# A change to a kernel

A Trainium2 kernel in Tile. Each change is traced through the code before it is run; then its result is given, and at the end why.

## The inputs

From the reference program:

~~~python
D_MODEL = 1024
BATCH = 1
SEQ = 512
DEPTH = 1
D_MIX = D_MODEL
HEAD_DIM = 64
D_RWKV = D_MIX // 2
D_NSA = D_MIX - D_RWKV
RWKV_HEADS = D_RWKV // HEAD_DIM
NSA_Q_HEADS = D_NSA // HEAD_DIM
NSA_KV_HEADS = 2
NSA_GROUP = NSA_Q_HEADS // NSA_KV_HEADS
D_KV = NSA_KV_HEADS * HEAD_DIM
LORA_W = 64
LORA_A = 64
LORA_G = 128
RWKV_SIZES = (D_RWKV, D_RWKV, D_RWKV, LORA_W, LORA_A, LORA_G)
N_RWKV_COLS = sum(RWKV_SIZES)
CMP_BLOCK = 32
CMP_STRIDE = 16
CMP_HIDDEN = 256
SEL_BLOCK = 64
SEL_TOPK = 16
WINDOW = 512
Q_BLOCK = 128
NSA_SIZES = (D_NSA, D_KV, D_KV, D_KV, D_KV, D_KV, D_KV, 3 * NSA_Q_HEADS)
N_NSA_COLS = sum(NSA_SIZES)
N_IN = N_RWKV_COLS + N_NSA_COLS
D_FF = -(-8 * D_MODEL // (3 * 256)) * 256
NORM_EPS = 1e-6
GN_EPS = 64e-5
NEG = -1e30
BIG = 1e30
kernel_name = 'hybrid_rwkv7_nsa_block'
~~~

The reference program's inputs, by name, type and shape:

~~~text
x: float32 [1, 512, 1024]
norm1_g: float32 [1, 1024]
w_in: float32 [1, 1024, 3096]
mu_shift: float32 [1, 1792]
rwkv_w0: float32 [1, 512]
rwkv_w2: float32 [1, 64, 512]
rwkv_a0: float32 [1, 512]
rwkv_a2: float32 [1, 64, 512]
rwkv_g2: float32 [1, 128, 512]
rwkv_k_k: float32 [1, 512]
rwkv_k_a: float32 [1, 512]
rwkv_r_k: float32 [1, 8, 64]
rwkv_lnx_w: float32 [1, 512]
rwkv_lnx_b: float32 [1, 512]
nsa_pe_k: float32 [1, 32, 64]
nsa_pe_v: float32 [1, 32, 64]
nsa_cmp_k_w1: float32 [1, 2048, 256]
nsa_cmp_k_w2: float32 [1, 256, 64]
nsa_cmp_v_w1: float32 [1, 2048, 256]
nsa_cmp_v_w2: float32 [1, 256, 64]
w_out: float32 [1, 1024, 1024]
norm2_g: float32 [1, 1024]
ffn_w_gate: float32 [1, 1024, 2816]
ffn_w_up: float32 [1, 1024, 2816]
ffn_w_down: float32 [1, 2816, 1024]
norm_f_g: float32 [1024]
~~~

## The kernel

This version passes the check below. Parts that the changes do not touch are left out, as marked.

~~~python
import math
from contextlib import ExitStack
import numpy as np
import heapq
import sys
import concourse.bass as bass
import concourse.tile as tile
from concourse import mybir
from concourse._compat import with_exitstack
F32 = mybir.dt.float32
F32R = mybir.dt.float32r
AF = mybir.ActivationFunctionType
OP = mybir.AluOpType
AX = mybir.AxisListType
GROUP = 880
# ... lines 16 to 21 stand in the diff
ENG = ("PE", "ACT", "DVE", "POOL", "SP")
TABLE = {"Sqrt": 1, "Silu": 2, "Exp": 3, "Tanh": 3}
LAT_OUT = {"PE": 197, "ACT": 145, "DVE": 128, "POOL": 90, "SP": 920}
def free_n(ap):
    n = 1
    for s, c in list(ap.ap)[1:]:
# ... lines 28 to 34 stand in the diff
    def __getattr__(self, m):
        f = getattr(self.real, m)
        def call(*a, **k):
            self.rec.add(self.eng, m, f, a, k)
        return call
def is_ap(x):
    return hasattr(x, "ap") and hasattr(x, "tensor")
class Rec:
    def __init__(self, nc):
# ... lines 44 to 46 left out
        self.scalar = Proxy(self, "ACT", nc.scalar)
        self.gpsimd = Proxy(self, "POOL", nc.gpsimd)
        self.tensor = Proxy(self, "PE", nc.tensor)
        self.sync = Proxy(self, "SP", nc.sync)
        self.glue = False
        self.claim = None
# ... lines 53 to 58 stand in the diff
        if eng == "SP" or m == "dma_start":
            n = free_n(a[0]) * a[0].ap[0][1]
            parts = a[0].ap[0][1]
            return 728 * n / 65536 * (2 if parts <= 64 or k.get("accum_op") is not None else 1)
        o = a[0]
        n = free_n(o)
        if eng == "PE":
            if m == "transpose":
                return n / 2.4 * 2 + 2.5
# ... lines 68 to 79 stand in the diff
            n = max(n, nin)
            if m == "reciprocal": return 70 + n * 6.25
# ... lines 82 to 93 stand in the diff
        shape = list(t.shape)
        sp = str(getattr(t, "_space", ""))
        if bass.MemoryType.DRAM in sp or not hasattr(t, "tag"):
            if not hasattr(t, "tag"):
                return None
            n = int(np.prod(shape))
            idx = ap.offset + sum(np.arange(c).reshape((-1,) + (1,) * (len(ap.ap) - 1 - j)) * s for j, (s, c) in enumerate(ap.ap))
            m = np.zeros(n, bool); m[np.asarray(idx).ravel()] = True
            return name, 0, 4, m
        row = int(np.prod(shape[1:]))
        p0, off = divmod(ap.offset, row)
        pd = next((j for j, (s, c) in enumerate(ap.ap) if s >= row), 0)
        pn = ap.ap[pd][1]
        q0, q1 = p0 // 32, (p0 + pn + 31) // 32
        if bass.MemoryType.PSUM in sp:
            return name, q0, q1, np.ones(1, bool)
        idx = np.zeros((1,), int) + off
        for s, c in [x for j, x in enumerate(ap.ap) if j != pd]:
            idx = (idx[:, None] + np.arange(c)[None, :] * s).ravel() if s else idx
# ... lines 113 to 119 stand in the diff
            sub = self.subarrays(a)
            free = not any(x & sub for x, _ in run) and bool(run)
            if free:
                top = max(z for _, z in run)
# ... lines 124 to 132 stand in the diff
                o.rowf = (w + self.cols(a, m, c) * self.share(a)) / o.cols
                self.deps(o, a, k)
                self.run = run + [(sub, c)] if free else [(sub, c)]
                return
            self.run = [(sub, c)]
        o = Op()
        o.i = len(self.ops); o.eng = eng; o.calls = [(f, a, k)]; o.a = a; o.k = k
        o.out = a[0].tensor.name
# ... lines 141 to 146 stand in the diff
        while fr.f_code.co_name in ("mm", "mm3", "call", "alt", "copy", "scaled", "plus", "minus", "times", "affine", "split", "weights", "load_raw"): fr = fr.f_back
        o.line = (fr.f_code.co_name, fr.f_lineno)
        o.table = 0
        if eng == "ACT" and m == "activation":
            fn = a[2] if len(a) > 2 else k["func"]
            o.table = TABLE.get(str(fn).split(".")[-1], 0)
        o.pred = {}; o.succ = []; o.tiles = []; o.alts = None
        o.port = {eng: self.locks(eng, m, a, k)}
        o.ps = set()
        self.deps(o, a, k)
        self.ops.append(o)
    def alt(self, *forms):
# ... lines 159 to 162 left out
        o.alts = {}
        for e, m, a, k in forms:
            o.port[e] = self.locks(e, m, a, k)
            o.alts[e] = ([(getattr(real[e].real, m), a, k)], self.cost(e, m, a, k))
    def locks(self, eng, m, a, k):
        n = sum(is_ap(x) and bass.MemoryType.PSUM not in str(x.space) for x in list(a[1:]) + [v for q, v in k.items() if q != "accum_out"] if is_ap(x) and free_n(x) > 1)
        if eng == "DVE":
            two = m in ("tensor_copy", "tensor_scalar") and bass.MemoryType.PSUM not in str(a[0].space)
            return n >= (1 if two else 2)
        return eng == "POOL" and m != "dma_start" and n > 0
    def subarrays(self, a):
        o = a[0]
        def span(ap):
            row = int(np.prod(list(ap.tensor.shape)[1:]))
# ... lines 177 to 183 stand in the diff
        n = free_n(a[0])
        return n * (2 if m == "transpose" else 1 if a[2].dtype == F32R else 4)
    def deps(self, o, a, k):
        eng = o.eng
        outs = [a[0]] + ([k["accum_out"]] if k.get("accum_out") is not None else [])
        ins = [x for x in list(a[1:]) + [v for q, v in k.items() if q != "accum_out"] if is_ap(x)]
        if self.claim is not None:
            name = self.claim.tensor.name
            T = self.t.setdefault(name, dict(t=self.claim.tensor, acc=[], first=o.i, n=0, ops=set()))
            T["ops"].add(o.i)
            if name not in o.tiles: o.tiles.append(name)
        for wr, aps in ((False, ins), (True, outs)):
            for ap in aps:
                rg = self.regions(ap)
                if rg is None: continue
                name, q0, q1, msk = rg
                if bass.MemoryType.PSUM in str(ap.space): o.ps.add(name)
                if name not in self.t:
                    self.t[name] = dict(t=ap.tensor, acc=[], first=o.i, n=0, ops=set())
                T = self.t[name]
                T["ops"].add(o.i)
                keep = []
                for (j, w, a0, a1, mk) in T["acc"]:
                    hit = a0 < q1 and q0 < a1 and (w or wr) and (mk & msk).any() and j != o.i
                    if hit:
                        o.pred[j] = 0
# ... lines 210 to 213 left out
                T["acc"] = keep
                if name not in [x for x in o.tiles]:
                    o.tiles.append(name)
    def schedule(self):
        ops = self.ops
        for o in ops:
            o.succ = []
            if o.alts:
                o.eng = next(iter(o.alts))
                o.calls, o.cost = o.alts[o.eng]
        for o in ops:
            for j in o.pred: ops[j].succ.append(o.i)
        pr = [0.0] * len(ops)
        for o in reversed(ops):
            c = o.cost + (2000 if o.eng == "SP" or o.name == "dma_start" else 0)
            pr[o.i] = c + max((pr[s] + (LAT_OUT[o.eng] if ops[s].eng != o.eng or o.eng != "PE" else 0) for s in o.succ), default=0)
        for o in ops: o.prio = pr[o.i] if o.i < self.ordered else -o.i if o.i < self.tail or o.eng == "PE" else pr[o.i] - self.tail - 1e6
        for o in ops[:self.first]: o.prio = 1e12 - o.i
        mid = ops[self.first:self.ordered] + [o for o in ops[self.tail:] if o.eng != "PE"]
        num = {}
        for o in mid: num[o.line[0]] = num.get(o.line[0], 0) + 1
        seen = {}
        for o in mid:
            k = o.line[0]
            n = seen[k] = seen.get(k, -1) + 1
            o.prio += self.bias.get(k, 0) + self.bias.get((k, n * 4 // num[k]), 0)
        tags = {}
        left = {}
        for name, T in self.t.items():
            t = T["t"]
            left[name] = len(T["ops"])
            b = t.tag_meta.bufs or 1
            g = tags.setdefault(t.tag, dict(bufs=b, fifo=[], free=[(0.0)] * b, ptr=0, id=t.tag))
            g["fifo"].append((T["first"], len(g["fifo"]), name))
# ... lines 248 to 250 left out
        for g in tags.values():
            g["fifo"].sort()
            for i, (_, _, n) in enumerate(g["fifo"]):
# ... lines 254 to 256 left out
        npred = [len(o.pred) for o in ops]
        ready = [0.0] * len(ops)
        cand = {e: set() for e in ENG}
        for o in ops:
            if not npred[o.i]:
                for e in o.alts or (o.eng,): cand[e].add(o.i)
        efree = {e: 0.0 for e in ENG}
        dma_free = 0.0
        port = 0.0
# ... lines 266 to 272 stand in the diff
            rem = o.cost
            t = s
            while rem > 1e-6:
                n = int(t // TICK)
                f = 1.0 if cnt.get(n - 1, 0) >= THR else 2.0
                step = min(rem * f, (n + 1) * TICK - t + 1e-6)
                cnt[n] = cnt.get(n, 0) + w * (step / f) / o.cost
                rem -= step / f
                t += step
            return t
        while len(order) < len(ops):
            best = None
            for e in ENG:
                if not cand[e]: continue
                pick = None
                ef = efree[e]
                lag = False
                if e == "PE":
# ... lines 291 to 297 stand in the diff
                    ahead = {}
                    for n in o.tiles:
                        if n not in alloced:
                            g = tagof[n]
                            x = ahead.get(g["id"], 0)
                            skip = 0
                            if fifo_i[n] != g["ptr"] + x:
# ... lines 305 to 307 left out
                                skip = sum(z not in alloced for _, _, z in g["fifo"][g["ptr"]:fifo_i[n]]) - x
# ... lines 309 to 317 left out
                    for n in o.ps:
# ... lines 319 to 321 left out
                    if PORT and o.port.get(e): s = max(s, port)
                    if o.alts:
                        f = s + o.alts[e][1]
                        if any(max(efree[x], est, port if PORT and o.port.get(x) else 0) + c[1] < f for x, c in o.alts.items() if x != e):
                            continue
                    if e == "ACT" and o.table and o.table != table: s2 = s + 1283
                    else: s2 = s
                    look = self.look.get(o.line[0], 0)
                    key = (max(s2 - look, ef) if look and s2 == s else s2 if s > ef or s2 > s else ef, -o.prio, i)
                    if lag and o.cols * o.rowf < 1.5 * o.cost:
                        key = (key[0] + lag, key[1], i)
# ... lines 333 to 338 stand in the diff
            o = ops[i]
            for x in o.alts or (e,): cand[x].discard(i)
            if o.alts:
                o.eng = e
                o.calls, o.cost = o.alts[e]
            o.start = s
            for n in o.tiles:
                if n not in alloced:
                    g = tagof[n]
                    heapq.heappop(g["free"])
                    alloced.add(n)
                    while g["ptr"] < len(g["fifo"]) and g["fifo"][g["ptr"]][2] in alloced: g["ptr"] += 1
            if e == "ACT" and o.table and o.table != table:
                s += 1283; table = o.table
            if e == "SP" or o.name == "dma_start":
                efree[e] = s + (450 if e == "SP" else 1000)
                ds = max(s + 1300, dma_free)
# ... lines 356 to 362 stand in the diff
            order.append(i)
            for n in o.tiles:
                left[n] -= 1
                tend[n] = max(tend.get(n, 0), o.end + LAT_OUT[e])
                if left[n] == 0:
                    heapq.heappush(tagof[n]["free"], tend[n])
            for j in o.succ:
                ready[j] = max(ready[j], o.end + (0 if e == "PE" == ops[j].eng else LAT_OUT[e]))
                npred[j] -= 1
                if npred[j] == 0:
                    for x in ops[j].alts or (ops[j].eng,): cand[x].add(j)
        self.order = order
        self.total = max(o.end for o in ops)
        return self.order
    def replay(self):
        for i in self.order:
            o = self.ops[i]
            for f, a, k in o.calls:
                f(*a, **k)
P = 128
T = 512
# ... lines 384 to 386 left out
NF = DFF // P
NH = 8
HD = 64
NHP = 4
C = 64
NC = T // C
NEPS = 1e-6
GEPS = 64e-5
NEG = -1e30
# ... lines 396 to 405 left out
C_BASE = 640
C_CB = 1152
C_ANY = 1280
C_QSC = 1281
C_NSL = 1285
# ... lines 411 to 414 left out
NCONST = 1462
# ... lines 416 to 432 left out
BIAS = {
# ... lines 434 to 447 left out
    'keys_split': (-326909, 32718, -53706, -48444, -215104),
# ... lines 449 to 466 left out
LOOK = {'head_spread': 300, 'norm_a': 300, 'out_w': 60, 'proj_plain': 300, 'parted': 130, 'blocks': 200, 'out_mm': 300, 'group_norm': 60, 'compress': 200, 'att_v': 130, 'keys_split': 300, 'shifted': 60, 'head_sums': 200, 'proj_tok': 130, 'chain': 60, 'solve': 60, 'added': 200, 'finish': 200}
def make_consts():
# ... lines 469 to 480 left out
    j = np.arange(T)[None, :]
    c[:, C_BASE:C_BASE + T] = np.where(j <= q, j - q, NEG)
    e = 16 * np.arange(32) + 31
    for qt in range(4):
        tt = p[:, None] + qt * P
        c[:, C_CB + 32 * qt:C_CB + 32 * qt + 32] = np.where(
            (e[None, :] <= tt) & (np.arange(32)[None, :] < 31), e[None, :] - tt, NEG)
# ... lines 488 to 491 left out
    for h in range(NH):
        c[:, C_NSL + h] = -(2.0 ** -(h + 1))
# ... lines 494 to 501 left out
def block_kernel(ctx, tc, xT, xtok, wfm, wtm, vecs, lora, g2w, w1k, w1v, w2k, w2v,
                 wout, wg, wu, wd, gfb, consts, out, dbg=None):
    nc = Rec(tc.nc)
    V, S, G, PE, SY = nc.vector, nc.scalar, nc.gpsimd, nc.tensor, nc.sync
    def mm(o, l, r, start=True, stop=True, glue=False):
        nc.glue = glue
        PE.matmul(o, l, r, start=start, stop=stop)
        nc.glue = False
    def mm3(o, ahi, alo, bhi, blo, first, last):
        mm(o, ahi, bhi, start=first, stop=False)
        mm(o, alo, bhi, start=False, stop=False)
        mm(o, ahi, blo, start=False, stop=last)
    def copy(o, i):
        nc.alt(("ACT", "activation", (o, i, AF.Copy), {}), ("DVE", "tensor_copy", (o, i), {}))
    def scaled(o, i, z):
        nc.alt(("DVE", "tensor_scalar", (o, i, z, None), dict(op0=OP.mult)),
               ("ACT", "activation", (o, i, AF.Copy), dict(scale=z)))
    def plus(o, a, b):
        nc.alt(("DVE", "tensor_tensor", (o, a, b), dict(op=OP.add)),
               ("POOL", "tensor_tensor", (o, a, b), dict(op=OP.add)))
    def minus(o, a, b):
        nc.alt(("DVE", "tensor_tensor", (o, a, b), dict(op=OP.subtract)),
               ("POOL", "tensor_tensor", (o, a, b), dict(op=OP.subtract)))
# ... lines 525 to 531 left out
        if dbg is not None and name in dbg:
            SY.dma_start(dbg[name], ap)
    def rows(par):
        return slice(par * HD, (par + 1) * HD)
    cp = ctx.enter_context(tc.tile_pool(name="cp", bufs=1))
    wp = ctx.enter_context(tc.tile_pool(name="wp", bufs=1))
    ps = ctx.enter_context(tc.tile_pool(name="ps", bufs=2, space=bass.MemoryType.PSUM))
# ... lines 539 to 541 left out
    cst = cp.tile([P, NCONST], F32, name="cst")
# ... lines 543 to 548 left out
    def s2(name, shape=(T,), dt=F32):
        return tp.tile([P] + list(shape), dt, name=name, tag="s2", bufs=N_S2)
    def sx(name, shape=(T,), dt=F32):
        return tp.tile([P] + list(shape), dt, name=name, tag="s2", bufs=N_S2)
    def s4(name, shape, dt=F32):
        return tp.tile([P] + list(shape), dt, name=name, tag="s4", bufs=N_S4)
    nbank = [0]
    def bank(tag, bufs):
        nbank[0] += 1
        return ps.tile([P, 512], F32, name=f"b{nbank[0]}", tag=tag, bufs=bufs)
    def bmm():
        return bank("mm", 2)
    def brw():
        return bank("rw", 3)
    def bat():
        return bank("at", 2)
    def load_raw(src, n, name):
        raw = tp.tile([P, n], F32, name=f"{name}w", tag="s2", bufs=N_S2)
# ... lines 567 to 570 left out
            hi = tp.tile([P, n], F32R, name=f"{name}h", tag="s2", bufs=N_S2)
            lo = tp.tile([P, n], F32R, name=f"{name}l", tag="s2", bufs=N_S2)
# ... lines 573 to 599 left out
        S.activation(hi, xr, AF.Copy, scale=vcol(V_G1 + k))
# ... lines 601 to 603 left out
    nc.first = len(nc.ops)
# ... lines 605 to 660 left out
        V.tensor_tensor(cur, o, R, op=OP.mult)
# ... lines 662 to 682 left out
        S.activation(inv, b, AF.Sqrt, bias=bias, scale=scale)
# ... lines 684 to 704 left out
    def lora_split(pwa):
        res = []
        for z in range(2):
            r, ro = rows(z), rows(1 - z)
# ... lines 709 to 719 left out
    def prep_a(hp, kinv, pwa):
        hs = slice(hp * P, (hp + 1) * P)
# ... lines 722 to 732 left out
        S.activation(wf, o, AF.Tanh, bias=hv[:, hp:hp + 1], scale=0.5)
        D1 = s2(f"D{hp}", (NC, C))
        for sign, src, dst in ((-1, kk, D1), (1, ta, kk)):
            S.activation(src, wf, AF.Exp, bias=epst[:, 2 + (sign + 1) // 2:3 + (sign + 1) // 2],
                         scale=sign * 0.5 * math.exp(-0.5))
# ... lines 738 to 745 left out
        S.activation(ta, oa, AF.Tanh, bias=hv[:, 4 + hp:5 + hp], scale=0.5)
        S.activation(kf, ta, AF.Identity, bias=hv[:, 12 + hp:13 + hp], scale=hv[:, 8 + hp:9 + hp])
# ... lines 748 to 751 left out
        V.scalar_tensor_tensor(ta, ta, 1.0, kk, op0=OP.add, op1=OP.mult)
# ... lines 753 to 760 left out
    def prep_b(hp):
# ... lines 762 to 765 left out
        for c4 in range(2):
            os_ = [brw(), brw()]
# ... lines 768 to 789 left out
    def solve():
# ... lines 791 to 801 left out
        for s in range(31):
# ... lines 803 to 807 left out
            if s % SOLVE_STEP == SOLVE_STEP - 1:
                yield
# ... lines 810 to 812 left out
        SY.dma_start(tscr[0], TS)
        SY.dma_start(tscr[1], TT)
        for par in range(2):
            d0 = par * 64
            SY.dma_start(T1[par * HD:par * HD + 32], tscr[0, d0:d0 + 32].rearrange("(h c) t j -> t h c j", c=NC))
            for b in range(2):
                p0 = par * HD + b * 32
                d0 = (par * 2 + b) * 32
                SY.dma_start(NMQ[par][p0:p0 + 32, :, :, b * 32:b * 32 + 32],
                             tscr[1, d0:d0 + 32].rearrange("(h c) s t -> s h c t", c=NC))
        yield T1, TS.rearrange("p (h c) j -> p h c j", c=NC)
    def offdiag(T1, Bs):
        for hh in range(2):
            o = brw()
            for u in range(16):
                hp, c = hh * 2 + u // NC, u % NC
                for par in range(2):
                    r0 = par * HD
                    mm(o[r0 + 32:r0 + 64, u * 32:(u + 1) * 32], NMQ[par][r0:r0 + 32, hp, c, 32:64], T1[r0:r0 + 32, hp, c, :])
            for par in range(2):
                r0 = par * HD + 32
                S.activation(Bs[r0:r0 + 32, hh * 2:hh * 2 + 2, :, :].rearrange("p h c j -> p (h c j)"), o[r0:r0 + 32, :],
                             AF.Copy)
        yield
        for hh in range(2):
            o = brw()
            for u in range(16):
                hp, c = hh * 2 + u // NC, u % NC
                for par in range(2):
                    r0 = par * HD
                    mm(o[r0:r0 + 32, u * 32:(u + 1) * 32], Bs[r0 + 32:r0 + 64, hp, c, :],
                       NMQ[par][r0 + 32:r0 + 64, hp, c, 32:64])
            for par in range(2):
                r0 = par * HD
                V.tensor_copy(NMQ[par][r0:r0 + 32, hh * 2:hh * 2 + 2, :, 32:64].rearrange("p h c j -> p (h c) j"),
                              o[r0:r0 + 32, :].rearrange("p (u j) -> p u j", j=32))
        yield
    feed, svs = {}, {}
    def supply(c):
        if c % 2 == 0:
            o = brw()
            ov = o.rearrange("p (h a v) -> p h a v", a=2, v=HD)
            for hp in range(NHP):
                mm(o[:, hp * P:(hp + 1) * P], pv[hp][:, c * C:(c + 2) * C], cst[:, C_CEN:C_CEN + P])
            for z in range(2):
                svs[c + z] = rk.tile([P, 2, NHP, HD], F32, name=f"SV{c + z}", tag="SV", bufs=N_SV)
                copy(svs[c + z][HD:P, 0], ov[rows(z), :, 0, :])
                copy(svs[c + z][0:HD, 1], ov[rows(z), :, 1, :])
        SV = svs.pop(c)
        BK = None
        if c < NC - 1:
            BK = rk.tile([P, NHP, 2, C], F32, name=f"BK{c}", tag="BK", bufs=2)
            o = brw()
            for hp in range(NHP):
                PE.transpose(o[:, hp * P:(hp + 1) * P], bk[:, hp, c, :, :].rearrange("p a t -> p (a t)"), ident)
            copy(BK.rearrange("p h a k -> p (h a k)"), o)
        o = brw()
        ov = o[:, 0:256].rearrange("p (h v) -> p h v", v=HD)
        for hp in range(NHP):
            for par in range(2):
                r = rows(1 - par)
                mm(ov[r, hp, :], NMQ[par][r, hp, c, 0:C], SV[r, par, hp, :])
        for par in range(2):
            r = rows(1 - par)
            copy(NMQ[par][r, :, c, 0:C], ov[r])
        feed[c] = (SV, BK)
    def chain():
        Sst = None
        supply(0)
        for c in range(NC):
            SV, BK = feed.pop(c)
            U = rk.tile([P, NHP, HD], F32, name=f"U{c}", tag="U", bufs=2)
            if Sst is not None:
                o = brw()
                ov = o[:, 0:256].rearrange("p (h v) -> p h v", v=HD)
                for hp in range(NHP):
                    for par in range(2):
                        mm(ov[rows(1 - par), hp, :], AR[rows(par), hp, c, 0, :], Sst[rows(par), hp, :])
                for par in range(2):
                    ro = rows(1 - par)
                    V.tensor_tensor(U[rows(par)], ov[ro], NMQ[par][ro, :, c, 0:C], op=OP.add)
            else:
                for par in range(2):
                    copy(U[rows(par)], NMQ[par][rows(1 - par), :, c, 0:C])
            yield
            o2 = brw()
            o2v = o2[:, 0:256].rearrange("p (h v) -> p h v", v=HD)
            for hp in range(NHP):
                for par in range(2):
                    r = rows(par)
                    mm(o2v[r, hp, :], NMQ[par][r, hp, c, 0:C], U[r, hp, :])
            copy(SV[0:HD, 0], o2v[0:HD])
            copy(SV[HD:P, 1], o2v[HD:P])
            if c + 1 < NC:
                supply(c + 1)
            yield
            if c < NC - 1:
                o3 = brw()
                o3v = o3[:, 0:256].rearrange("p (h v) -> p h v", v=HD)
                for hp in range(NHP):
                    for par in range(2):
                        mm(o3v[rows(par), hp, :], BK[:, hp, par, :], SV[:, par, hp, :])
                Sn = rk.tile([P, NHP, HD], F32, name=f"S{c}", tag="S", bufs=2)
                dcb = DC[:, :, c:c + 1].broadcast_to([P, NHP, HD])
                if Sst is None:
                    V.tensor_tensor(Sn, o3v, dcb, op=OP.mult)
                else:
                    V.tensor_tensor(Sn, o3v, Sst, op=OP.add)
                    V.tensor_tensor(Sn, Sn, dcb, op=OP.mult)
            o4 = brw()
            o4v = o4[:, 0:256].rearrange("p (h t) -> p h t", t=C)
            for hp in range(NHP):
                for par in range(2):
                    mm(o4v[rows(par), hp, :], SV[:, par, hp, :], NMQ[par][:, hp, c, C:2 * C], start=hp == 0, stop=Sst is None and hp == NHP - 1)
            if Sst is not None:
                for hp in range(NHP):
                    for par in range(2):
                        r = rows(par)
                        mm(o4v[r, hp, :], Sst[r, hp, :], AR[r, hp, c, 1, :], start=False, stop=hp == NHP - 1)
            copy(AR[:, :, c, 1, :], o4v)
            if c < NC - 1:
                Sst = Sn
            yield
    yhi, ylo = [None] * 8, [None] * 8
    def group_norm():
        YT = AR[:, :, :, 1, :]
        show("YT", YT)
        Y2 = rk.tile([P, 2, 4, T], F32R, name="Y2", tag="s16", bufs=4)
        gs = rk.tile([P, 2, 4, T], F32, name="gs", tag="s16", bufs=4)
# ... lines 942 to 948 left out
        sgp = split(sg, T, "sg")
        g2p = split(g2s, 512, "g2")
        yield
        for hp in range(NHP):
# ... lines 953 to 955 left out
            V.tensor_tensor(y.rearrange("p (c t) -> p c t", t=C), YT[:, hp], o.rearrange("p (c t) -> p c t", t=C), op=OP.mult)
            S.activation(y, y, AF.Identity, bias=vcol(V_LB + hp), scale=vcol(V_LW + hp))
            o = brw()
            head_spread(o, hp, bs)
            V.tensor_tensor(pv[hp], o, pv[hp], op=OP.mult)
            plus(y, y, pv[hp])
            og = brw()
            sl = slice(hp * P, (hp + 1) * P)
            mm3(og, g2p[0][:, sl], g2p[1][:, sl], sgp[0], sgp[1], True, True)
            V.tensor_tensor(y, y, og, op=OP.mult)
            yhi[hp], ylo[hp] = Y2[:, 0, hp, :], Y2[:, 1, hp, :]
            copy(yhi[hp], y)
            minus(ylo[hp], y, yhi[hp])
# ... lines 969 to 975 stand in the diff
    KC = cp.tile([P, 2, 2, 32], F32R, name="KC")
    vc = {}
    def proj_q(g):
# ... lines 979 to 990 stand in the diff
        V.tensor_tensor(d[key], o, R, op=OP.mult)
    def proj_tok():
        ots = [bmm(), bmm(), bat(), bat()]
        for k in range(KD):
            hi, lo = weights(wtm[:, k * NT:(k + 1) * NT], NT, f"wt{k}")
            for t in range(4):
                ts_ = slice(t * P, (t + 1) * P)
                mm3(ots[t][:, 0:NT], xhi[k][:, ts_], xlo[k][:, ts_], hi, lo, k == 0, k == KD - 1)
            if k % 2:
                tick()
        for t in range(4):
            o = ots[t]
            S.activation(VT[t // 2][:, t % 2, :], o[:, 0:256], AF.Copy, scale=rt[:, t:t + 1])
# ... lines 1004 to 1018 stand in the diff
        for kv in range(2):
            zr = zc[z][rows(kv)].rearrange("p (c j) -> p j c", j=16)
            for jp in range(2):
                for half in range(2):
                    S.activation(blk[rows(jp), 8 * half:8 * half + 8, kv, 0:31], zr[:, jp::2, half:half + 31], AF.Copy)
            plus(blk[:, :, kv, 0:31], blk[:, :, kv, 0:31],
                            vec[:, pe:pe + 16].unsqueeze(2).broadcast_to([P, 16, 31]))
        return blk
    def compress():
        blks = [blocks(0, V_PEK), blocks(1, V_PEV)]
        hb = bat()
        yield
        for q in range(8):
            ws = [load_raw(src[:, 2 * q:2 * q + 2, :].rearrange("p j n -> p (j n)"), 512, f"w1{z}{q}")
                  for z, src in ((0, w1k), (1, w1v))]
            for j in range(2):
                jj = 2 * q + j
                for z in range(2):
                    mm(hb[rows(z), 0:256], blks[z][:, jj, :, :].rearrange("p k c -> p (k c)"),
                       ws[z][:, j * 256:j * 256 + 256], start=jj == 0, stop=jj == 15)
            yield
# ... lines 1040 to 1045 left out
        S.activation(ht, ht, AF.Tanh, scale=math.sqrt(2.0 / math.pi))
        V.scalar_tensor_tensor(hx, ht, 1.0, hx, op0=OP.add, op1=OP.mult)
        o = bat()
        for j in range(2):
            PE.transpose(o[:, j * P:(j + 1) * P], hx[:, j * P:(j + 1) * P], ident)
        hT = small("pchT", 3, (2, P))
        S.activation(hT.rearrange("p j c -> p (j c)"), o[:, 0:256], AF.Copy, scale=0.5)
        hV = blks[0].rearrange("p a b c -> p (a b c)")[:, 0:512].rearrange("p (a b c d) -> p a b c d", a=2, b=2, c=4)
        for j in range(2):
            S.activation(hV[:, j], hT[:, j, 64:P].rearrange("p (k c) -> p k c", c=32).unsqueeze(2)
                         .broadcast_to([P, 2, 4, 32]), AF.Copy)
        wv = cp.tile([P, 2, P + HD], F32, name="wv")
        SY.dma_start(wv[:, :, 0:P], w2k)
        SY.dma_start(wv[:, :, P:P + HD], w2v)
        o = bat()
        for j in range(2):
            mm(o[:, 0:64], wv[:, j, 0:P], hT[:, j, 0:64], start=j == 0, stop=j == 1)
# ... lines 1063 to 1065 left out
        V.tensor_copy(KC[:, :, 0, :], kcv)
        V.tensor_tensor(KC[:, :, 1, :], kcv, KC[:, :, 0, :], op=OP.subtract)
        VC = s2("VC", (2, 4, HD))
        G.memset(VC, 0.0)
        o = bat()
        for kv in range(2):
            for j in range(2):
                mm(o[:, kv * HD:(kv + 1) * HD], hV[:, j, kv].rearrange("p r c -> p (r c)"), wv[:, j, P:P + HD],
                   start=j == 0, stop=j == 1)
        for g in range(4):
            r = slice(g * 32, (g + 1) * 32)
            V.tensor_copy(VC[r, :, g, :], o[r, 0:P].rearrange("p (k d) -> p k d", d=HD))
        vc[0] = VC
    slb = cst[:, C_SL:C_SL + NH].unsqueeze(2).broadcast_to([P, NH, 32])
    ob, pct, ph = {}, {}, {}
    on = [sx(f"on{g}") for g in range(4)]
    def small(name, bufs, shape=(NH,)):
        return tp.tile([P] + list(shape), F32, name=name, tag=name[:2], bufs=bufs)
# ... lines 1084 to 1092 stand in the diff
        V.tensor_tensor(pc, ov[:, :, 0, :],
                        cst[:, C_CB + 32 * qt:C_CB + 32 * qt + 32].unsqueeze(1).broadcast_to([P, NH, 32]), op=OP.add)
        V.tensor_tensor(pc, ov[:, :, 1, :], pc, op=OP.add)
        V.tensor_reduce(sc, pc, axis=AX.X, op=OP.max)
        minus(pc, pc, sc.unsqueeze(2).broadcast_to([P, NH, 32]))
        times(pc, pc, slb)
        S.activation(pc, pc, AF.Exp)
        V.tensor_reduce(sc, pc, axis=AX.X, op=OP.add)
        V.reciprocal(sc, sc)
        V.tensor_tensor(sc, sc, gt[:, qt, :, 0], op=OP.mult)
        if qt == 0:
            V.tensor_scalar(sc, sc, cst[:, C_ANY:C_ANY + 1], None, op0=OP.mult)
        times(pc, pc, sc.unsqueeze(2).broadcast_to([P, NH, 32]))
        pct[qt] = pc
    def att_cmp_t(qt):
        o = bat()
        for kv in range(2):
            PE.transpose(o[:, kv * P:(kv + 1) * P], pct[qt][:, kv * 4:kv * 4 + 4, :].rearrange("p h c -> p (h c)"), ident)
        pt = small(f"pt{qt}", 1, (256,))
        copy(pt, o[:, 0:256])
        pct[qt] = pt
    def att_s(qt, br):
        n = qt + 1
        qs = slice(qt * P, (qt + 1) * P)
        mx = small(f"mx{qt}{br}", 3)
        sm = small(f"sm{qt}{br}", 3)
        if qt >= 2 and br == 0:
            pb = rk.tile([P, 2, 4, T], F32, name=f"pb{qt}{br}", tag="s16", bufs=4)
            pt = [[pb[:, kv, g, 0:n * P] for g in range(4)] for kv in range(2)]
        elif qt >= 2:
            pq = [[s4(f"p{qt}{br}{kv}{i}", (2, T)) for i in range(2)] for kv in range(2)]
            pt = [[pq[kv][g // 2][:, g % 2, 0:n * P] for g in range(4)] for kv in range(2)]
        elif qt == 1:
            pq = [s4(f"p{qt}{br}{kv}", (4, 256)) for kv in range(2)]
            pt = [[pq[kv][:, g, :] for g in range(4)] for kv in range(2)]
        else:
# ... lines 1129 to 1154 stand in the diff
        if br == 0:
            ob[qt] = bank("ot", 1)
        for k in range(n):
            pts = []
            for kv in range(2):
                o = bat()
                for g in range(4):
                    PE.transpose(o[:, g * P:(g + 1) * P], pt[kv][g][:, k * P:(k + 1) * P], ident)
                pT = sx(f"pT{qt}{br}{k}{kv}")
                copy(pT, o)
                pts.append(pT)
            for kv in range(2):
                mm(ob[qt][rows(kv), :], VT[k // 2][:, k % 2, br * P + kv * HD:br * P + (kv + 1) * HD], pts[kv],
                   start=br == 0 and k == 0, stop=False, glue=kv == 1)
            yield
        if br == 1:
            for g in range(4):
                for kv in range(2):
                    mm(ob[qt][rows(kv), g * P:(g + 1) * P], vc[0][:, kv, g, :], pct[qt][:, kv * P:(kv + 1) * P],
                       start=False, stop=g == 3)
            for g in range(4):
                copy(on[g][:, qt * P:(qt + 1) * P], ob[qt][:, g * P:(g + 1) * P])
    def drain(*gens):
        gens = list(gens)
        while gens:
            for g in list(gens):
                if next(g, StopIteration) is StopIteration:
                    gens.remove(g)
    SY.dma_start(lor, lora)
    SY.dma_start(g2s, g2w)
# ... lines 1185 to 1196 left out
    S.activation(sg, pdg, AF.Tanh, scale=0.5)
# ... lines 1198 to 1221 left out
    proj_plain(18, "kn0", kn, 0)
    proj_plain(19, "kn1", kn, 1)
    proj_tok()
    while plan:
        tick()
    for z in sv:
        T1 = z or T1
# ... lines 1229 to 1236 stand in the diff
    att_cmp(QORDER[0])
    drain(att_s(QORDER[0], 0), od)
    steps = [(qt, br) for qt in QORDER for br in range(2)]
    rwkv = [ch, gn]
    def advance(n):
        for _ in range(n):
            while rwkv and next(rwkv[0], StopIteration) is StopIteration:
                rwkv.pop(0)
    for i, (qt, br) in enumerate(steps):
        if br == 0:
# ... lines 1247 to 1253 left out
        for _ in att_v(qt, br):
# ... lines 1255 to 1258 left out
    Yn = rk.tile([P, 2, 4, T], F32R, name="Yn", tag="s16", bufs=4)
    for g in range(4):
        yhi[4 + g], ylo[4 + g] = Yn[:, 0, g, :], Yn[:, 1, g, :]
        copy(yhi[4 + g], on[g])
        minus(ylo[4 + g], on[g], yhi[4 + g])
    hb_ = [[bmm(), brw()], [bmm(), brw()], [bat(), brw()], [bat(), bank("ot", 1)]]
    wo = {}
    def out_mm(k, t, half):
        ts_ = slice(t * P, (t + 1) * P)
# ... lines 1268 to 1281 left out
    for t in range(4):
        SY.dma_start(h[t], xtok[:, t, :])
# ... lines 1284 to 1286 left out
    def norm_a(t):
        scr = [s2(f"scr{t}{half}") for half in range(2)]
        for half in range(2):
            hs = slice(half * 512, half * 512 + 512)
            V.tensor_tensor(h[t][:, hs], hb_[t][half], h[t][:, hs], op=OP.add)
            S.activation(scr[half], h[t][:, hs], AF.Square, accum_out=ms2[:, t, half:half + 1])
        r = ms2[:, t, 0:1]
        V.tensor_tensor(r, r, ms2[:, t, 1:2], op=OP.add)
        S.activation(r, r, AF.Sqrt, bias=epst[:, 0:1], scale=1.0 / D)
        V.reciprocal(r, r)
        for half in range(2):
            V.tensor_scalar(scr[half], h[t][:, half * 512:half * 512 + 512], r, None, op0=OP.mult)
        scrs.append(scr)
    def norm_b(t, banks):
        ts_ = slice(t * P, (t + 1) * P)
        for k4 in range(2):
            o = banks[k4]
            for j in range(4):
                k = k4 * 4 + j
                PE.transpose(o[:, j * P:(j + 1) * P], scrs[t][k4][:, j * P:(j + 1) * P], ident)
            for j in range(4):
                S.activation(ub[:, k4, t // 2, j, t % 2 * P:t % 2 * P + P], o[:, j * P:(j + 1) * P], AF.Copy,
                             scale=vcol(V_G2 + k4 * 4 + j))
    nb = {0: ("mm", "rw"), 1: ("mm", "rw"), 2: ("at", "rw"), 3: ("at", "ot")}
    nbufs = {"mm": 2, "rw": 3, "at": 2, "ot": 1}
# ... lines 1312 to 1322 left out
    order = ["mm", "rw", "mm", "rw", "at", "rw", "at", "ot"]
# ... lines 1324 to 1329 left out
    def xsplit(names, blocks, o, q=0):
        for q, (nm, b) in enumerate(zip(names, blocks), q):
            if nm == "b22":
                S.activation(o[:, q, 1], b, AF.Copy, scale=-1.0)
                S.activation(o[:, q, 0], o[:, q, 1].bitcast(F32), AF.Copy, scale=-1.0)
                G.dma_start(o[:, q, 1], b, accum_op=OP.add)
# ... lines 1336 to 1348 left out
    def wsplit(p, z, nm, raw):
        hi = s2(f"{WNAMES[z]}{p}{nm}h", dt=F32R)
        lo = s2(f"{WNAMES[z]}{p}{nm}l", dt=F32R)
        if nm in ("a12", "a22") or nm == "a11" and 0 < p < NPRE:
            S.activation(lo, raw, AF.Copy, scale=-1.0)
            S.activation(hi, lo.bitcast(F32), AF.Copy, scale=-1.0)
            G.dma_start(lo, raw, accum_op=OP.add)
# ... lines 1356 to 1359 left out
    sums, sums2 = {}, {}
    def factor(p, nm):
        for z in range(2):
# ... lines 1363 to 1370 left out
            elif nm in ("s1", "s2"):
                if (p, z) not in sums:
                    sums[p, z] = s2(f"{WNAMES[z]}s{p}")
                    V.tensor_tensor(sums[p, z], w(1, 0), w(1, 1), op=OP.add)
# ... lines 1375 to 1387 left out
    def product(p, nm, x):
        o = fb()
        for z in range(2):
            hi, lo = wf.pop((p, z, nm))
            for j in range(4):
                sl = slice(j * P, (j + 1) * P)
                cs = slice(z * 256, z * 256 + 256)
# ... lines 1395 to 1403 left out
        V.tensor_tensor(c, o, b, op=OP.add)
# ... lines 1405 to 1419 left out
    def step(p, nm):
# ... lines 1421 to 1450 left out
    V.tensor_tensor(b11, b12, b11, op=OP.subtract)
# ... lines 1452 to 1454 left out
    V.tensor_tensor(b11, b22, b11, op=OP.subtract)
    xsplit(("t2",), (b11,), x2, 1)
    x3 = xtile("x3")
    V.tensor_tensor(b12, b22, b12, op=OP.subtract)
    xsplit(("t3", "b22"), (b12, b22), x3)
    V.tensor_tensor(b21, b21, b11, op=OP.subtract)
# ... lines 1461 to 1464 left out
        S.activation(x4h[q], x4l[q].bitcast(F32), AF.Copy, scale=-1.0)
# ... lines 1466 to 1475 left out
    last = araw[NF - 1]
# ... lines 1477 to 1482 left out
    def added(o, t, half):
        hs = h[t][:, half * 512:half * 512 + 512]
        V.tensor_tensor(hs, o, hs, op=OP.add)
        sq = s2(f"fs{half}{t}")
        S.activation(sq, hs, AF.Square, accum_out=ms3[:, t, half:half + 1])
# ... lines 1488 to 1492 left out
        S.activation(r, r, AF.Sqrt, bias=epst[:, 0:1], scale=1.0 / D)
        V.reciprocal(r, r)
        a, b = h[t][:, 0:512], h[t][:, 512:1024]
        S.activation(a, a, AF.Copy, scale=r)
# ... lines 1497 to 1512 left out
        V.tensor_tensor(lo, raw, o, op=OP.subtract)
# ... lines 1514 to 1544 left out
        V.tensor_tensor(b12, b12, b11, op=OP.subtract)
# ... lines 1546 to 1548 left out
        V.tensor_tensor(b22, b22, b12, op=OP.subtract)
# ... lines 1550 to 1556 left out
    sums = []
# ... lines 1558 to 1562 left out
    def onto(t, half, c):
        hs = h[t][:, half * 512:half * 512 + 512]
# ... lines 1565 to 1571 left out
        V.tensor_tensor(b12, b22, b12, op=OP.subtract)
# ... lines 1573 to 1583 left out
        V.tensor_tensor(t2s[p], b21, t2s[p], op=OP.subtract)
# ... lines 1585 to 1603 left out
    for t in range(2):
        hs = h[2 + t][:, 0:512]
        V.tensor_tensor(hs, o7[t], hs, op=OP.add)
# ... lines 1607 to 1616 left out
        nc.bias[k] = v[0]
# ... lines 1618 to 1622 left out
def pack(a):
# ... lines 1624 to 1629 left out
    cols = []
# ... lines 1631 to 1646 left out
    def tiles(m):
# ... lines 1648 to 1651 left out
    def pc(v):
# ... lines 1653 to 1667 left out
    rows = [np.arange(hp * P, (hp + 1) * P) for hp in range(4)]
# ... lines 1669 to 1699 left out
~~~

## The check

Each version is built for the chip and then run in the instruction-level simulator with its race detector on. The run must end, and the outputs must be finite and agree with the reference within bounds. A version can fail by a data race, a semaphore race, a deadlock, NaN or inf, wrong values, a read of memory that it has not written, or a refusal by the build. The simulator fills memory that was never written with NaN and refuses most reads of bytes that still belong to an earlier tile. Tile gives a tile its slot at its first write; tiles of one tag take their slots in the order in which the code first writes them, while other ready work may be reordered; a deadlock over slots is found when the kernel is built.

## Change 1, to the kernel above

~~~diff
--- before.py
+++ after.py
@@ -16,6 +16,8 @@
 THR = 3400.0
 ANY = {'s2': 24, 's16': 3, 'at': 8, 'mm': 3, 's4': 3}
 PORT = 1.0
+OFFS = 0.0
+SWITCH = 48.0
 PACE = 0.8
 LAGD = 0.0
 COLD = 0.0
@@ -28,7 +30,7 @@
         n *= c
     return n
 class Op:
-    __slots__ = ("i", "eng", "calls", "out", "a", "k", "cost", "pred", "succ", "tiles", "prio", "table", "start", "end", "name", "line", "cols", "rowf", "alts", "port", "ps")
+    __slots__ = ("i", "eng", "calls", "out", "a", "k", "cost", "pred", "succ", "tiles", "prio", "table", "start", "end", "name", "line", "cols", "rowf", "alts", "port", "ps", "form", "gc")
 class Proxy:
     def __init__(self, rec, eng, real):
         self.rec, self.eng, self.real = rec, eng, real
@@ -53,6 +55,7 @@
         self.look = {}
         self.bias = {}
         self.run = []
+        self.fixed = None
         self.ordered = self.tail = 1 << 30
         self.first = 0
     def cost(self, eng, m, a, k):
@@ -68,12 +71,15 @@
             l, r = a[1], a[2]
             p = 1 if r.dtype == F32R else 4
             K, M = l.ap[0][1], free_n(l)
-            c = max(n, 256 if p == 1 else 32) / 2.4 * p
-            return c + 2.5 * (p + 1) / 2 if p == 1 else c + 5
+            if p == 1 and K <= 32: return 340
+            if p == 1: return max(n / 2.4 + 13.4, 109)
+            return max(n, 32) / 2.4 * p + 5
         psum = any(is_ap(x) and bass.MemoryType.PSUM in str(x.space) for x in list(a))
         if eng == "ACT":
             ex = any(is_ap(k.get(z)) for z in ("bias", "scale"))
             ps = is_ap(a[1]) and bass.MemoryType.PSUM in str(a[1].space)
+            step = max(s for s, c in list(a[1].ap)[1:]) if is_ap(a[1]) and a[1].ap[0][1] <= 64 and n == 248 else 1
+            if step > 1: return 93 + n * 1.85
             return (51 if ps else 93) + n * 0.834 + (93 if ex else 0) + (93 if k.get("accum_out") is not None else 0)
         if eng == "DVE":
             nin = free_n(a[1]) if len(a) > 1 and is_ap(a[1]) else n
@@ -82,12 +88,27 @@
             if m in ("tensor_copy", "tensor_scalar", "memset"):
                 return 65 + n * (1.04 if psum or "rearr" in m else 0.53) + (60 if m == "tensor_scalar" else 0)
             if m == "scalar_tensor_tensor": return 130 + n * 1.04
-            if m == "tensor_tensor_scan": return 70 + n
-            return 70 + n * 1.04
+            if m == "tensor_tensor_scan": return 70 + n * 2.08
+            return 70 + n * 1.04 + (OFFS if o.ap[0][1] <= 64 and not psum and self.moved(a) else 0)
         if m == "tensor_scalar" and any(is_ap(x) for x in a[2:]): return 270 + n * 3.2
         if m == "tensor_tensor": return 150 + n * 2.1
         if m == "memset": return 30 + n * 0.84
         return 130 + n * 0.9
+    def plain(self, m, a):
+        n = free_n(a[0])
+        if m == 'transpose': return n / 2.4 * 2 + 2.5
+        p = 1 if a[2].dtype == F32R else 4
+        c = max(n, 256 if p == 1 else 32) / 2.4 * p
+        return c + 2.5 * (p + 1) / 2 if p == 1 else c + 5
+    def moved(self, a):
+        def first(ap):
+            return ap.offset // int(np.prod(list(ap.tensor.shape)[1:]))
+        return len({first(x) for x in a if is_ap(x)}) > 1
+    def form(self, m, a):
+        w = a[1]
+        K, M = w.ap[0][1], (w.ap[0][1] if m == "transpose" else free_n(w))
+        if m == "transpose": return 128, 128
+        return tuple(32 if z <= 32 else 64 if z <= 64 else 128 for z in (K, M))
     def regions(self, ap):
         t = ap.tensor
         name = t.name
@@ -113,7 +134,8 @@
         m = np.zeros(row, bool); m[idx] = True
         return name, q0, q1, m
     def add(self, eng, m, f, a, k):
-        c = self.cost(eng, m, a, k)
+        c = old = self.cost(eng, m, a, k)
+        if eng == 'PE': old = self.plain(m, a)
         last = self.ops[-1] if self.ops else None
         if eng == "PE":
             run = [] if m == "transpose" else self.run
@@ -124,9 +146,13 @@
                 inc = (-11 if c < 60 else 53 if c < 300 else 23) + max(0, c - top)
             else:
                 inc = c
-            if last is not None and last.eng == "PE" and (self.glue or last.out == a[0].tensor.name and last.cost + inc < GROUP):
+            if last is not None and last.eng == "PE" and (self.glue or last.out == a[0].tensor.name and last.gc + inc + old - c < GROUP):
                 o = last
                 w = o.cols * o.rowf
+                fm = self.form(m, a)
+                o.gc += inc + old - c
+                if fm != o.form[1]: inc += SWITCH
+                o.form = o.form[0], fm
                 o.cost += inc
                 o.calls.append((f, a, k))
                 o.cols += self.cols(a, m, c)
@@ -141,6 +167,8 @@
         o.cost = c
         o.name = m
         if eng == "PE":
+            o.form = (self.form(m, a),) * 2
+            o.gc = old
             o.rowf = self.share(a)
             o.cols = self.cols(a, m, c)
         fr = sys._getframe(2)
@@ -177,7 +205,8 @@
             p0 = ap.offset // row
             return p0 // 32, (p0 + ap.ap[0][1] + 31) // 32
         c0, c1 = span(o)
-        return sum(1 << c for c in range(c0, c1))
+        r0, r1 = span(a[1])
+        return sum(1 << 4 * r + c for c in range(c0, c1) for r in range(r0, r1))
     def share(self, a):
         return a[1].ap[0][1] * free_n(a[1]) / 16384
     def cols(self, a, m, c):
@@ -266,7 +295,9 @@
         used = {}
         table = 0
         order = []
+        fixed = self.fixed
         TICK = 10240 / 3
+        form = None
         cnt = {}
         def pe_end(o, s):
             w = o.cols * o.rowf
@@ -291,7 +322,7 @@
                     n = int(ef // TICK)
                     cold = cnt.get(n - 1, 0) < THR
                     lag = COLD if cold else LAGD if cnt.get(n, 0) < (ef - n * TICK) * PACE else 0
-                for i in cand[e]:
+                for i in (cand[e] if fixed is None else [x for x in fixed[e][:1] if x in cand[e]]):
                     o = ops[i]
                     est = ready[i]
                     ok = True
@@ -333,6 +364,7 @@
                     if pick is None or key < pick[0]: pick = (key, i, s)
                 if pick is None: continue
                 if best is None or pick[2] < best[2]: best = (e, pick[1], pick[2])
+            if best is not None and fixed is not None: fixed[best[0]].pop(0)
             if best is None:
                 raise RuntimeError("no slot is left for any operation")
             e, i, s = best
@@ -356,7 +388,11 @@
                 o.end = ds + o.cost
                 dma_free = o.end
             else:
-                o.end = pe_end(o, s) if e == "PE" else s + o.cost
+                if e == "PE":
+                    sw = SWITCH if form is not None and form != o.form[0] else 0
+                    form = o.form[1]
+                    o.end = pe_end(o, s + sw)
+                else: o.end = s + o.cost
                 efree[e] = o.end
                 if o.port.get(e): port = o.end
             for n in o.ps: used.setdefault(n, {})[e] = o.end + LAT_OUT[e]
@@ -969,7 +1005,7 @@
             show(f"y{hp}", y)
             yield
     NT = 280
-    QS = {}
+    QH, QL = {}, {}
     kn, zc, KH, KL = {}, {}, {}, {}
     VT = [s2(f"VT{j}", (2, 256)) for j in range(2)]
     gt = cp.tile([P, 4, NH, 3], F32, name="gt")
@@ -979,12 +1015,9 @@
         o = proj(14 + g)
         qf = s2(f"qf{g}")
         V.scalar_tensor_tensor(qf, o, cst[:, C_QSC + g:C_QSC + g + 1], R, op0=OP.mult, op1=OP.mult)
-        for kv in range(2):
-            r, ro = rows(kv), rows(1 - kv)
-            st = s2(f"QS{g}{kv}", dt=F32R)
-            copy(st[r], qf[r])
-            minus(st[ro], qf[r], st[r])
-            QS[kv, g] = st
+        QH[g], QL[g] = s2(f"QH{g}", dt=F32R), s2(f"QL{g}", dt=F32R)
+        copy(QH[g], qf)
+        minus(QL[g], qf, QH[g])
     def proj_plain(i, name, d, key):
         o = proj(i)
         d[key] = s2(name)
@@ -1004,15 +1037,10 @@
             S.activation(gt[:, t].rearrange("p h b -> p (h b)"), o[:, 256:NT], AF.Tanh, scale=hrt[:, t:t + 1])
         gf = gt.rearrange("p t h b -> p (t h b)")
         affine(gf, gf, 0.5, 0.5)
-    def keys_split(br, kv):
-        r, ro = rows(kv), rows(1 - kv)
-        kh = sx(f"kh{br}{kv}", dt=F32R)
-        kl = sx(f"kl{br}{kv}", dt=F32R)
-        copy(kh[r], kn[br][r])
-        minus(kl[r], kn[br][r], kh[r])
-        SY.dma_start(kh[ro].bitcast(F32), kh[r].bitcast(F32))
-        SY.dma_start(kl[ro].bitcast(F32), kl[r].bitcast(F32))
-        KH[br, kv], KL[br, kv] = kh, kl
+    def keys_split(br):
+        KH[br], KL[br] = sx(f"kh{br}", dt=F32R), sx(f"kl{br}", dt=F32R)
+        copy(KH[br], kn[br])
+        minus(KL[br], kn[br], KH[br])
     def blocks(z, pe):
         blk = s4(f"blk{z}", (16, 2, 32))
         G.memset(blk[:, :, :, 31], 0.0)
@@ -1084,9 +1112,13 @@
     def att_cmp(qt):
         qs = slice(qt * P, (qt + 1) * P)
         o = bat()
-        for h in range(NH):
-            kv, g = h // 4, h % 4
-            mm(o[:, h * 64:(h + 1) * 64], QS[kv, g][:, qs], KC[:, kv].rearrange("p a c -> p (a c)"))
+        for g in range(4):
+            for z in range(2):
+                for kv in range(2):
+                    r, c = rows(kv), (kv * 4 + g) * 64
+                    mm(o[:, c:c + (32 if z else 64)], (QH, QL)[z][g][r, qs],
+                       KC[r, kv, 0, :] if z else KC[r, kv].rearrange("p a c -> p (a c)"),
+                       start=g + z + kv == 0, stop=g == 3 and z + kv == 2)
         pc = small(f"pc{qt}", 3, (NH, 32))
         sc = small(f"sc{qt}", 2)
         ov = o.rearrange("p (h a c) -> p h a c", a=2, c=32)
@@ -1129,26 +1161,26 @@
             pq = s4(f"p{qt}{br}", (2, 4, P))
             pt = [[pq[:, kv, g, :] for g in range(4)] for kv in range(2)]
         ph[qt, br] = pt
-        for kv in range(2):
-            for g in range(4):
+        for g in range(4):
+            os_ = [bmm(), bmm()]
+            for z, (q_, k_) in enumerate(((QH, KH), (QL, KH), (QH, KL))):
+                for kv in range(2):
+                    r = rows(kv)
+                    mm(os_[kv][:, 0:n * P], q_[g][r, qs], k_[br][r, 0:n * P], start=z == 0, stop=z == 2, glue=z + kv > 0)
+            for kv in range(2):
                 h = kv * 4 + g
-                o = bmm()
-                mm(o[:, 0:n * P], QS[kv, g][:, qs], KH[br, kv][:, 0:n * P], start=True, stop=False)
-                mm(o[:, 0:n * P], QS[kv, g][:, qs], KL[br, kv][:, 0:n * P], start=False, stop=True)
-                V.tensor_tensor_reduce(pt[kv][g], o[:, 0:n * P], cst[:, C_BASE + (4 - n) * P:C_BASE + T], 1.0, 2 * NEG,
+                V.tensor_tensor_reduce(pt[kv][g], os_[kv][:, 0:n * P], cst[:, C_BASE + (4 - n) * P:C_BASE + T], 1.0, 2 * NEG,
                                        op0=OP.add, op1=OP.max, accum_out=mx[:, h:h + 1])
-            hs = slice(kv * 4, kv * 4 + 4)
-            V.tensor_tensor(mx[:, hs], mx[:, hs], cst[:, C_NSL + kv * 4:C_NSL + kv * 4 + 4], op=OP.mult)
-            for g in range(4):
-                h = kv * 4 + g
-                S.activation(pt[kv][g], pt[kv][g], AF.Exp, bias=mx[:, h:h + 1], scale=2.0 ** -(h + 1),
-                             accum_out=sm[:, h:h + 1])
-            V.reciprocal(sm[:, hs], sm[:, hs])
-            V.tensor_tensor(sm[:, hs], sm[:, hs], gt[:, qt, hs, 1 + br], op=OP.mult)
-            for g in range(4):
-                h = kv * 4 + g
-                scaled(pt[kv][g], pt[kv][g], sm[:, h:h + 1])
-            yield
+            if g % 2:
+                yield
+        V.tensor_tensor(mx, mx, cst[:, C_NSL:C_NSL + NH], op=OP.mult)
+        for h in range(NH):
+            S.activation(pt[h // 4][h % 4], pt[h // 4][h % 4], AF.Exp, bias=mx[:, h:h + 1], scale=2.0 ** -(h + 1),
+                         accum_out=sm[:, h:h + 1])
+        V.reciprocal(sm, sm)
+        V.tensor_tensor(sm, sm, gt[:, qt, :, 1 + br], op=OP.mult)
+        for h in range(NH):
+            scaled(pt[h // 4][h % 4], pt[h // 4][h % 4], sm[:, h:h + 1])
     def att_v(qt, br):
         n = qt + 1
         pt = ph.pop((qt, br))
@@ -1229,8 +1261,7 @@
     for _ in cg:
         pass
     for br in range(2):
-        for kv in range(2):
-            keys_split(br, kv)
+        keys_split(br)
     od = offdiag(*T1)
     ch = chain()
     gn = group_norm()
~~~

### Trace

1. The diff, hunk by hunk.
- Constants: `OFFS`, `SWITCH` added; numbers for the cost model only.
- `__slots__`: `form`, `gc` added.
- `Rec.__init__`: `self.fixed = None`.
- `cost`: new PE, ACT and DVE times; helpers `plain`, `moved`, `form`.
- `add`: grouping test uses `last.gc`; `SWITCH` enters `inc`; new PE ops get `form`, `gc`.
- `subarrays`: the mask now holds row groups of `a[1]` as well as column groups of the output.
- `schedule`: `fixed`, `form`, a switch cost in `pe_end`.
- `QS` becomes `QH`, `QL`: 8 tiles [128, 512] F32R, tag `s2`, in `proj_q`.
- `keys_split(br)`: `KH[br]`, `KL[br]`, 4 tiles of `s2` for 8; the half-copy DMAs go.
- `att_cmp`: 16 matmuls with K=64 into one `bat()` tile (tag `at`, 2 bufs).
- `att_s`: two `bmm()` tiles per `g` (tag `mm`, 2 bufs), 6 matmuls with K=64; softmax tail over all 8 heads; yields move.
- Call site: `keys_split(br)` once per `br`.

2. Do the recorder hunks break the build or drop a dependency? `fixed` is `None`, so `cand[e]` is walked as before. `o.form` is read only for `e == "PE"` and is set for every new PE op; `last.gc` is read after `last.eng == "PE"`. In `cost`, `r.dtype` is read for matmuls only. `self.deps(o, a, k)` still runs for glued calls. `OFFS` is 0.0 and `moved` only reads offsets. These hunks change the replay order and the grouping, and Tile draws its waits from the replayed calls.

3. Who writes `QH`, `QL`, `KH`, `KL` before the first read? `copy(QH[g], qf)` and `minus(QL[g], qf, QH[g])` cover all 128 partitions × 512; `keys_split` does the same from `kn[br]`. Both inputs of `minus` start at partition 0 in SBUF, legal on DVE or POOL. The removed DMAs ordered only the copied halves `kh[ro]`, `kl[ro]`, which no longer exist. The count of `s2` tiles is 8 for 8 on the query side and 4 for 8 on the key side, so slot pressure does not grow.

4. `att_s` by hand, qt=0, br=0, g=0: n=1, `os_ = [bmm(), bmm()]`. z=0: kv=0 writes `os_[0][:, 0:128]` from `QH[0][0:64, 0:128]` × `KH[0][0:64, 0:128]` with start; kv=1 writes `os_[1]` from partitions 64..127 with start. z=1 adds QL·KH, z=2 adds QH·KL with stop. At qt=3: n=4, 512 columns, one full bank each. The two row tiles write two live tiles, hence two banks, and each bank has one start. The dropped term QL·KL is the one `mm3` also drops.

5. Can the glued group starve for slots? `glue=z + kv > 0` joins the six matmuls into one op that needs both `mm` slots. The previous pair is freed by the two `V.tensor_tensor_reduce` reads, which wait only on earlier matmuls and on `pt`, `mx`. No cycle arises from the printed lines; the driver at lines 1247 to 1258 is left out. A generator still runs to its end under `drain`, so the tail after the last `yield` is recorded there. `mx` and `sm` have all 8 columns written by `accum_out` before the full-width reads.

6. `att_cmp` values, with `c = (kv * 4 + g) * 64`:
- g=0, z=0, kv=0: columns 0..63, operands at partitions 0..63, start true.
- g=0, z=0, kv=1: columns 256..319, operands at partitions 64..127, start false.
- g=0, z=1, kv=0: columns 0..31, QL × `KC[r, 0, 0, :]`, start false.
- g=0, z=1, kv=1: columns 256..287.
- g=2, z=0: columns 128..191 and 384..447.
- g=3, z=1, kv=1: columns 448..479, stop true.

Does one start serve eight column groups? The Trainium skill, "PSUM — Partial Sum Buffer", states that a first matmul clears the written-bits of the whole bank on the quadrants it writes, and that later groups on disjoint columns then overwrite. The output spans 128 partitions, so all four quadrants clear; z=0 overwrites and z=1 adds. All 512 columns are written before `ov` is read. `KC[:, :, 0, :]` and `KC[:, :, 1, :]` are written on all partitions in `compress`; lines 1063 to 1065, which form `kcv`, are left out. The sums are right in program order.

7. Do two row tiles write one bank × quadrant at once? Calls 1 and 2 of step 6: lhsT `QH[0][0:64, qs]` is row tile 0..63, lhsT `QH[0][64:128, qs]` is row tile 64..127. Both have M=128, so both write `o[:, ...]` on partitions 0..127, all four quadrants, of the one tile `o = bat()`. The same skill page states that different row tiles may not reach one bank at the same time, that software must synchronise them, and that disjoint columns of the same bank × quadrant still collide. The Trainium skill, "TensorE: Matmul & The Clock Gate", states that matmuls on distinct row groups run concurrently, starting a few nanoseconds apart; start and end in program order do not exclude overlap.

8. What separates the two calls? Tile gives two TensorE instructions queue order only, with no semaphore. In `add`, `last.out == a[0].tensor.name` holds. `plain` for n=64 with F32R gives 256/2.4 + 2.5 ≈ 109, so `gc` is 109. `cost` gives 109; the masks of step 1 are now disjoint (rows 0,1 against rows 2,3), `free` is true, and `inc` = 53. The test reads 109 + 53 + 0 = 162 < 880, so call 2 joins the op of call 1. `replay` issues an op's calls back to back, with no instruction between. Nothing orders them beyond issue.

9. Is this new, against the row-tiled matmuls already printed? In `supply`, `mm(ov[r, hp, :], NMQ[par][r, ...], SV[r, ...])` gives each row tile its own output half; `chain` uses `ov[rows(1 - par)]` and `o2v[r]`; `offdiag` uses 32-partition slices at `r0`. Each row tile there has its own quadrants. The old `att_cmp` used K=128, a single row tile. The new `att_cmp` is the first printed place where two row tiles share bank and quadrant, and `att_s` in step 4 avoids it through its two tiles.

10. Weighing. Steps 2 to 6 close: the riskiest of those, the single start in `att_cmp`, is closed by `start=g + z + kv == 0` on a 128-partition output. Step 7 does not close. The conflict lies in the first two matmuls of `att_cmp(QORDER[0])`, held adjacent on every schedule by the grouping of step 8, and it is recorded before any `att_s`. A slot deadlock from unprinted driver lines is possible only, and ranks below. The forecast is a PSUM bank conflict between two row tiles in the `at` bank.

Verdict before the run: it fails with a data race (chance of passing: 12 in 100).

### Result

The version failed with a data race.

~~~text
PsumBankConflict: PSUM bank conflict (core 0): PE WRITE(b63_449) and the earlier PE WRITE(b63_449) both use PSUM bank 6, partitions 0-31, and nothing orders them: the earlier instruction is PE instruction #864 and engine PE is only synchronized with PE instructions through #825. PSUM collision: two Tensor Engine matmuls from different row tiles (stationary operands at SBUF partitions 0 and 64, tiling mode 64x128) write the same PSUM bank quadrant (partitions 0-127 and 0-127) without ordering. The PE array runs different row tiles of one tiling mode concurrently; on trn2 this is NRT error 1004 (PSUM_COLLISION) at 4 or more fp32 columns per matmul and silently wrong sums at 1-2 columns.
Prior Instruction I-3127 :  PE Matmult wait:S[DVE_49]>=303 out=[dt.float32@b63_449_set:[[512, 128], [1, 64]]] in=[dt.float32r@KC_128_set:[[128, 64], [1, 64]], dt.float32r@QH0_316_set+128:[[512, 64], [1, 128]]] start_tensor_calc=True stop_tensor_calc=False tile_size=(64, 128) tile_position=(0, 0) 
Current Instruction I-3128 :  PE Matmult out=[dt.float32@b63_449_set+256:[[512, 128], [1, 64]]] in=[dt.float32r@KC_128_set+8256:[[128, 64], [1, 64]], dt.float32r@QH0_316_set+32896:[[512, 64], [1, 128]]] start_tensor_calc=False stop_tensor_calc=False tile_size=(64, 128) tile_position=(64, 0) 
~~~

## Trying a fix

Step 7 found this fault. I-3127 and I-3128 are the kv=0 and kv=1 matmuls at g=0, z=0 in `att_cmp`: tile positions (0, 0) and (64, 0), one tile b63_449 at +0 and +256. Separate banks per `kv` keep K=64 and mend it; `att_s` already does so.

~~~diff
--- before.py
+++ after.py
@@ -1112,18 +1112,20 @@
     def att_cmp(qt):
         qs = slice(qt * P, (qt + 1) * P)
-        o = bat()
+        os_ = [bat(), bat()]
         for g in range(4):
             for z in range(2):
                 for kv in range(2):
-                    r, c = rows(kv), (kv * 4 + g) * 64
-                    mm(o[:, c:c + (32 if z else 64)], (QH, QL)[z][g][r, qs],
+                    r, c = rows(kv), g * 64
+                    mm(os_[kv][:, c:c + (32 if z else 64)], (QH, QL)[z][g][r, qs],
                        KC[r, kv, 0, :] if z else KC[r, kv].rearrange("p a c -> p (a c)"),
-                       start=g + z + kv == 0, stop=g == 3 and z + kv == 2)
+                       start=g + z == 0, stop=g == 3 and z == 1, glue=g + z + kv > 0)
         pc = small(f"pc{qt}", 3, (NH, 32))
         sc = small(f"sc{qt}", 2)
-        ov = o.rearrange("p (h a c) -> p h a c", a=2, c=32)
-        V.tensor_tensor(pc, ov[:, :, 0, :],
-                        cst[:, C_CB + 32 * qt:C_CB + 32 * qt + 32].unsqueeze(1).broadcast_to([P, NH, 32]), op=OP.add)
-        V.tensor_tensor(pc, ov[:, :, 1, :], pc, op=OP.add)
+        for kv in range(2):
+            ov = os_[kv][:, 0:256].rearrange("p (h a c) -> p h a c", a=2, c=32)
+            pk = pc[:, kv * 4:kv * 4 + 4, :]
+            V.tensor_tensor(pk, ov[:, :, 0, :],
+                            cst[:, C_CB + 32 * qt:C_CB + 32 * qt + 32].unsqueeze(1).broadcast_to([P, 4, 32]), op=OP.add)
+            V.tensor_tensor(pk, ov[:, :, 1, :], pk, op=OP.add)
         V.tensor_reduce(sc, pc, axis=AX.X, op=OP.max)
         minus(pc, pc, sc.unsqueeze(2).broadcast_to([P, NH, 32]))
~~~

Partitions 0..63 now feed only `os_[0]` and 64..127 only `os_[1]`, two live tiles in two banks. Each bank gets one start, eight matmuls and columns 0..255, all written before the reads. The new risk is that the glued operation needs both `at` slots at once; the printed users free theirs without waiting on it, but the slot test and the driver are partly left out. A second, hidden fault in `att_s` ranks below that. Chance of passing: 84 in 100.

The patched version passed the check.

The run confirms that one `at` tile per `kv` removes the conflict and that the values and slots hold; the patched version was not run on a chip. It cures the fault and keeps the K=64 matmuls. It gives up the single bank: one glued operation now needs both `at` slots. That glue was not tested alone, so its need is not proven. The printed code shows no other place to mend.

## Why change 1 failed

The deciding rule is in the Trainium skill, "PSUM — Partial Sum Buffer": different row tiles may not write one bank and quadrant at the same time, and software must order them. Before the change, `QS[kv, g][:, qs]` spanned 128 partitions, a single row tile. A chip would be harmed: the same page reports error 1004 at 4 or more fp32 columns per matmul, and these write 64 or 32 (not run).

The trace in hindsight. Step 7 decided it. Step 8's sum holds: 109 + 53 + 0 = 162.

Step 9 holds for the matmuls it names, but it leaves out `o4v` and is false at "the first printed place where two row tiles share bank and quadrant": in `chain`, `mm(o4v[rows(par), ...], SV[:, par, hp, :], ...)` spans 128 partitions, and `mm(o4v[r, ...], Sst[r, ...], ...)` at par=1 then writes the same output partitions 64..127 from operands that start at partition 64. The two use different tile sizes; that this keeps them outside the rule is likely, as the message limits it to one tiling mode.

Steps 5 and 6 rested partly on left-out lines. The patched version leaves `att_s` alone and passes, which settles the `mm` slot doubt for that build, and its values agree with the reference.

To carry over. When a change cuts a matmul into row tiles, such as halves at partitions 0 and 64, list for each row tile its PSUM tile and output partitions. Two row tiles of one tiling mode that write one bank and quadrant with nothing but queue order between them can collide even on disjoint columns. Give each its own PSUM tile or its own quadrants, or make the second write wait until the first has completed.
